# A change to a kernel

A Trainium2 kernel in raw Bass. Each change is traced through the code before it is run; then its result is given, and at the end why.

## The inputs

From the reference program:

~~~python
D_MODEL = 1024
BATCH = 1
SEQ = 256
DEPTH = 1
DEC_BATCH = 1
DEC_SEQ = 1024
PAST_LEN = 256
GRID_W = 64
HEAD_DIM = 64
D_A = 512
H_A = D_A // HEAD_DIM
D_B = 512
H_B = D_B // HEAD_DIM
R_DECAY = 64
R_ICLR = 64
R_GATE = 128
WIN_ROWS = 8
WIN_COLS = 16
D_FF = 2816
N_MOD = 6
D_IN = 3 * D_A + R_DECAY + R_ICLR + R_GATE + 3 * D_B + 2 * D_MODEL
EPS = 1e-6
GN_EPS = 64e-5
DECAY_SCALE = 0.606531
NEG_INF = -1e30
Q_BLOCK = 128
ATTN_SCALE = HEAD_DIM ** -0.5
kernel_name = "hybrid_rwkv7_natten_prefix_denoise_step"
_drawn_inputs = setup_inputs
def setup_inputs(seed: int = 0) -> dict:
    key = jax.random.key(seed)
    ks = jax.random.split(key, 31)
    nrm = lambda i, shape, scale=1.0: scale * jax.random.normal(ks[i], shape, jnp.float32)
    conv_center = jnp.array([0.0, 1.0, 0.0], jnp.float32)[None, :, None]
    return {
        'x_prompt': nrm(0, (BATCH, SEQ, D_MODEL)),
        'x_sample': nrm(1, (DEC_BATCH, DEC_SEQ, D_MODEL)),
        'c': nrm(2, (DEC_BATCH, D_MODEL)),
        'cache_k': nrm(3, (DEC_BATCH, DEPTH, H_B, PAST_LEN, HEAD_DIM)),
        'cache_v': nrm(4, (DEC_BATCH, DEPTH, H_B, PAST_LEN, HEAD_DIM)),
        'state_rwkv': nrm(5, (DEC_BATCH, DEPTH, 2, H_A, HEAD_DIM, HEAD_DIM), 0.5),
        'c_ctx': nrm(6, (D_MODEL,)),
        'norm1_g': 1.0 + nrm(7, (DEPTH, D_MODEL), 0.02),
        'norm2_g': 1.0 + nrm(8, (DEPTH, D_MODEL), 0.02),
        'w_ada': nrm(9, (DEPTH, D_MODEL, N_MOD * D_MODEL), 0.5 * D_MODEL ** -0.5),
        'b_ada': nrm(10, (DEPTH, N_MOD * D_MODEL), 0.01),
        'w_in': nrm(11, (DEPTH, D_MODEL, D_IN), D_MODEL ** -0.5),
        'conv_rkv': conv_center + nrm(12, (DEPTH, 3, 3 * D_A), 0.3),
        'decay_w0': nrm(13, (DEPTH, 2, D_A), 0.5),
        'decay_up': nrm(14, (DEPTH, 2, R_DECAY, D_A), 0.5 * R_DECAY ** -0.5),
        'iclr_a0': nrm(15, (DEPTH, 2, D_A), 0.5),
        'iclr_up': nrm(16, (DEPTH, 2, R_ICLR, D_A), 0.5 * R_ICLR ** -0.5),
        'gate_up': nrm(17, (DEPTH, R_GATE, D_A), R_GATE ** -0.5),
        'k_k': 0.85 + nrm(18, (DEPTH, D_A), 0.1),
        'k_a': 1.0 + nrm(19, (DEPTH, D_A), 0.1),
        'r_k': nrm(20, (DEPTH, H_A, HEAD_DIM), 0.5),
        'gn_w': 1.0 + nrm(21, (DEPTH, D_A), 0.02),
        'gn_b': nrm(22, (DEPTH, D_A), 0.01),
        'rel_bias': nrm(23, (DEPTH, H_B, 2 * WIN_ROWS - 1, 2 * WIN_COLS - 1), 0.5),
        'w_out_a': nrm(24, (DEPTH, D_A, D_MODEL), D_A ** -0.5),
        'w_out_b': nrm(25, (DEPTH, D_B, D_MODEL), D_B ** -0.5),
        'w_out': nrm(26, (DEPTH, D_MODEL, D_MODEL), D_MODEL ** -0.5),
        'w_ffn_up': nrm(27, (DEPTH, D_MODEL, 2 * D_FF), D_MODEL ** -0.5),
        'conv_ffn': conv_center + nrm(28, (DEPTH, 3, D_FF), 0.3),
        'w_ffn_down': nrm(29, (DEPTH, D_FF, D_MODEL), D_FF ** -0.5),
        'norm_f_g': 1.0 + nrm(30, (D_MODEL,), 0.02),
    }
def setup_inputs(seed=0):
    import zlib
    import numpy as np
    out = dict(_drawn_inputs(seed))
    spreads = {}
    factors = {'cache_k': 52.024,
     'cache_v': 43.92,
     'state_rwkv': 8.0,
     'norm2_g': 8.0,
     'k_k': 11.069,
     'gn_w': 33.308,
     'gn_b': 63.964,
     'rel_bias': 58.749,
     'norm_f_g': 2.749}
    for name, (base, spread) in spreads.items():
        noise = np.random.default_rng([zlib.crc32(name.encode()), seed]).standard_normal(out[name].shape)
        drawn = base * np.exp(spread * noise) if base else spread * noise
        out[name] = __import__('jax').numpy.asarray(drawn.astype(out[name].dtype))
    for name, factor in factors.items():
        out[name] = (out[name] * factor).astype(out[name].dtype)
    return out
~~~

## The kernel

This version passes the check below. Parts that the changes do not touch are left out, as marked.

~~~python
import concourse.bass as bass
from concourse import mybir
from concourse.alu_op_type import AluOpType as ALU
from contextlib import ExitStack, contextmanager
import numpy as np
F32 = mybir.dt.float32
F32R = mybir.dt.float32r
ACT = mybir.ActivationFunctionType
AX = mybir.AxisListType
P = 128
D = 1024
KB = D // P
CTX, LAT = 256, 1024
T = CTX + LAT
# ... lines 15 to 20 left out
ROWS = LAT // GRID
# ... lines 22 to 47 left out
        at, n = CONSTS[name]
# ... lines 49 to 60 left out
    before = [s < t, s > t]
# ... lines 62 to 76 left out
class Steps:
# ... lines 78 to 84 left out
    def link(self, ins):
        self.step(ins)
        self.settle()
    @contextmanager
    def loop(self, first, last, per):
        before = self.n
# ... lines 91 to 95 left out
def one_head(view, h):
    return view[64 * h:64 * h + 64]
def build(nc, dram):
    ctx = ExitStack()
    with ctx:
        def sem(name):
            return ctx.enter_context(nc.semaphore(name))
        WORDS = 53200
        MEMORY_AT = -(-nc.sbuf_base // 32) * 32
        placed = []
        PS = ctx.enter_context(nc.psum_tensor("PS", [P, 8, 512], F32))
        def view(at, *dims, dtype=F32):
            n = int(np.prod(dims))
            assert at + n <= WORDS, (at, dims)
            placed.append(nc.alloc_sbuf_tensor_at(f"buffer{len(placed)}", [P, n], dtype, offset=MEMORY_AT + 4 * at, align_bytes=4))
            v = placed[-1][:, :]
            if len(dims) == 2:
                v = v.rearrange("p (a b) -> p a b", b=dims[1])
            if len(dims) == 3:
                v = v.rearrange("p (a b c) -> p a b c", b=dims[1], c=dims[2])
            return v
        class Space:
            def __init__(self, at):
                self.at = at
            def __call__(self, *dims, dtype=F32):
                v = view(self.at, *dims, dtype=dtype)
# ... lines 122 to 126 left out
        mod = keep(48, 2)
# ... lines 128 to 151 left out
        RING = WORDS - 6 * KB * P
        ring = Space(RING)
        raw = [ring(KB, P) for _ in range(2)]
        hi, lo = [None, None], [None, None]
        for s in range(2):
            hi[s], lo[s] = ring(KB, P, dtype=F32R), ring(KB, P, dtype=F32R)
        s1 = Space(FREE)
        hH = s1(KB, T, dtype=F32R)
        ybT = s1(NP, T)
        AFTER_YB = s1.at
        LO_AT = AFTER_YB + 12 * T
        h_full = view(LO_AT, KB, T)
        hL = view(LO_AT, KB, T, dtype=F32R)
        UPPER = LO_AT + KB * T
        x10 = s1(TB, D)
        diag = s1(TB, P)
        sq = s1(2, D)
        assert s1.at <= LO_AT
        s2 = Space(AFTER_YB)
        qkv_lo = view(s2.at, 3, KB, P, dtype=F32R)
        qkv_ring = s2(3, KB, P)
        NU = 4 + ROWS
        qbd = s2(NU, P)
        kT = s2(T)
        vtok = s2(TB, P)
        vodd = s2(TB - 3, P)
        kctok = s2(2, P)
        kcT = s2(CTX)
# ... lines 180 to 185 stand in the diff
        rowstat = s2(3, 3)
        assert s2.at <= LO_AT
        s2 = Space(UPPER)
        pT = [pT, view(s2.at, 6, P)]
        val_T = s2(T)
        qkv_hi = s2(3, KB, P, dtype=F32R)
# ... lines 192 to 201 stand in the diff
        ada_in = [sem(f"ada_in{s}") for s in range(4)]
        ada_used = sem("ada_used")
        sumsq_done = sem("sumsq_done")
        diag_ready = sem("diag_ready")
        cond_ready = sem("cond_ready")
        mod_done = sem("mod_done")
        gsc_ready = sem("gsc_ready")
        h_done = sem("h_done")
        h_rounded, h_split = sem("h_rounded"), sem("h_split")
        qkv_split = sem("qkv_split")
        h_out_a, h_out_d = sem("h_out_a"), sem("h_out_d")
        act_steps, dve_steps, pool_steps = (sem(n) for n in ("act_steps", "dve_steps", "pool_steps"))
        qkv_in = [sem(f"qkv_in{s}") for s in range(3)]
        cache_in = [sem(f"cache_in{s}") for s in range(3)]
        proj_done = sem("proj_done")
        proj_out_a, proj_out_d = sem("proj_out_a"), sem("proj_out_d")
        vodd_in = sem("vodd_in")
        newkv_out = sem("newkv_out")
        scored = sem("scored")
        win_out, ctx_out = sem("win_out"), sem("ctx_out")
        max_ready, exp_done, recip_ready, p_ready = (sem(n) for n in ("max_ready", "exp_done", "recip_ready", "p_ready"))
        pt_done = sem("pt_done")
        pt_out_a, pt_out_d = sem("pt_out_a"), sem("pt_out_d")
        o_done, o_out = sem("o_done"), sem("o_out")
        zeroed = sem("zeroed")
        PROJ = 16
        PROJ_A, PROJ_D = 10, 6
        def unit_window(u):
            r = u - 4
            r0 = min(max(r - WIN_R // 2, 0), ROWS - WIN_R)
            return r0, (r0 - r + WIN_R - 1) * 64
        def unit_keys(u):
            if u < 4:
                return [(vtok, 0), (vtok, 1)]
            r0, _ = unit_window(u)
            src = [(vtok, 2 + r0 // 2 + b) for b in range(4)] if r0 % 2 == 0 else \
# ... lines 238 to 244 stand in the diff
        kk = s3(NP, T)
        KK_AT = LO_AT
        ya = s3(NP, T)
        assert s3.at == UPPER
        xwa = s3(T)
        SXG_AT = s3.at
        sxg = s3(T)
        assert s3.at <= RING
        codes = view(WORDS - 4 * NP * P, 2, 2, NP * P)
        w3 = Space(FREE + KB * T)
        ZP = T + 3
        zpad = w3(2, ZP)
        convt = w3(ZP - 2)
        w3 = Space(FREE + KB * T)
        kksq = w3(2, T)
        inv_tok = w3(TB, 8)
        norm8 = w3(T)
        sd_tok = view(WORDS - TB * 8, TB, 8)
        wk = Space(FREE)
        AR = wk(2, NP, 192)
        GB = wk(2, NP, 192)
        GK = wk(2, NP, 192)
        Bt = wk(2, NP, P)
        Kt = wk(2, NP, P)
        Vt = wk(2, NP, P)
        Q = wk(2, NP, P)
        S = wk(2, NP, P)
# ... lines 272 to 288 left out
        assert wk.at <= WORDS - 4 * NP * P, wk.at
# ... lines 290 to 322 left out
        hL4 = view(FREE + KB * T, KB, T, dtype=F32R)
        yb4 = view(KK_AT, NP, T)
        mix = view(FREE + 2 * KB * T, KB, T)
        mixL = view(FREE + 2 * KB * T, KB, T, dtype=F32R)
        assert FREE + 3 * KB * T == LO_AT
        gates = view(UPPER, 2, T)
        mixH = view(FREE, KB, T, dtype=F32R)
        x_again = view(FREE + KB * T, TB, D)
        X1_AT = KK_AT + 4
        x1 = view(X1_AT, KB, T)
        x1sq = view(UPPER + 4, T)
        x1sq_sum = view(UPPER + 4 + T, T)
        assert UPPER + 4 + 2 * T <= RING
        diag2 = view(FREE + 2 * KB * T, TB, P)
        h2H = view(FREE, KB, T, dtype=F32R)
        h2_scaled_x = view(FREE + KB * T, KB, T)
        h2L = view(FREE + KB * T, KB, T, dtype=F32R)
        s5 = Space(FREE + 2 * KB * T)
        factH = s5(3, T, dtype=F32R)
        factL = view(s5.at, 3, T, dtype=F32R)
# ... lines 343 to 348 left out
        y_tok = view(FREE, 4, D)
        y_sq = view(FREE + 4 * D, D)
        gain_f = view(FREE + 5 * D, D)
        tstat = view(FREE + 6 * D, 2, TB)
# ... lines 353 to 371 left out
        xt_done, xt_out, x1_out = (sem(n) for n in ("xt_done", "xt_out", "x1_out"))
        x1sq_ready, x1sq_added, ms_done, ms_ready, diag2_ready, rs_done, h2_scaled, h2_rounded, h2_ready = (
            sem(n) for n in ("x1sq_ready", "x1sq_added", "ms_done", "ms_ready", "diag2_ready", "rs_done", "h2_scaled",
                             "h2_rounded", "h2_ready"))
        u_copied, uconv_ready, gelu_ready, fact_ready, fact_rounded, fact_split, down_out = (
            sem(n) for n in ("u_copied", "uconv_ready", "gelu_ready", "fact_ready", "fact_rounded", "fact_split",
                             "down_out"))
        gain_in, yt_done, yss_ready, y_ready = (sem(n) for n in ("gain_in", "yt_done", "yss_ready", "y_ready"))
        y_stored = [sem(f"y_stored{s}") for s in range(4)]
        block = ctx.enter_context(nc.Block())
        @block.sync
        def _(sp):
            sp.dma_start(cst, dram["consts"]).then_inc(consts_in, 16)
            sp.dma_start(prm, dram["params"]).then_inc(consts_in, 16)
            sp.dma_start(cond_raw.rearrange("p c k -> p (c k)"), dram["cond"].to_broadcast([P, 2 * D])).then_inc(consts_in, 16)
            def load_first(q):
                if q >= 4:
                    sp.wait_ge(ada_used, 2 * q - 6)
                sp.dma_start(ada_first[:, q % 4, :].rearrange("p (a k) -> p a k", k=D),
                             dram["w_ada"][2 * q:2 * q + 2].rearrange("a p k -> p a k")).then_inc(ada_in[q % 4], 16)
            for q in range(2):
                load_first(q)
            for b in range(TB):
                sp.dma_start(x10[:, b, :], dram["x"][b]).then_inc(x_in[b], 16)
                if b in (3, 6):
# ... lines 397 to 405 stand in the diff
                for s, col in enumerate((B_Q, B_K, B_V)):
# ... lines 407 to 412 stand in the diff
                for hh in range(2):
                    rb = dram["rel"]
# ... lines 415 to 422 stand in the diff
                sp.dma_start(vodd[64:128, :, :], vtok[0:64, 3:3 + nodd, :]).then_inc(vodd_in, 16)
                sp.wait_ge(proj_out_d, i * PROJ_D + PROJ_D)
                sp.dma_start(dram["new_k"][bass.ds(i, 1)].rearrange("a b s c -> s (a b) c"), newk[:, :, :]).then_inc(newkv_out, 16)
                sp.dma_start(dram["new_v"][bass.ds(i, 1)].rearrange("a b s c -> s (a b) c"), vtok[:, 0:2, :]).then_inc(newkv_out, 16)
                if first:
                    sp.wait_ge(h_split, KB)
# ... lines 429 to 436 stand in the diff
            def load_tile(s, src, split=None):
                if split is not None:
                    sp.wait_ge(w_split, split)
                sp.dma_start(raw[s].rearrange("p k n -> p (k n)"), src).then_inc(w_in[s], 16)
            def w_in_block(idx):
                return dram["w_in"][bass.ds(idx, 1)].rearrange("a p n -> p (a n)")
            sp.wait_ge(proj_done, (NP - 1) * PROJ + 1 + 12)
            for s in range(2):
                load_tile(s, w_in_block(s))
            sp.wait_ge(o_out, NP * 2 * NU)
            sp.dma_start(dram["yb_kept"], ybT.rearrange("p j t -> p (j t)")).then_inc(yb_kept, 16)
            with sp.Fori(1, RKV_TILES // 2) as i:
                for s in range(2):
                    load_tile(s, w_in_block(i * 2 + s), i * 2 + (s - 1))
            sp.wait_ge(w_used, RKV_TILES)
            sp.dma_start(codes[:, :, :, :].rearrange("p q d n -> p (q d n)"), dram["codes"]).then_inc(state_in, 16)
            sp.wait_ge(z_out, 14)
            sp.dma_start(dram["sxg_kept"], sxg).then_inc(sxg_kept, 16)
            sp.wait_ge(si_zeroed, 1)
            for d in range(2):
                for h in range(2):
                    sp.dma_start(SI[64 * h:64 * h + 64, d, :, 64 * h:64 * h + 64],
                                 dram["state"][d, :, 64 * h:64 * h + 64, :].rearrange("j v k -> v j k")).then_inc(state_in, 16)
            for d in range(2):
                sp.wait_ge(fin_read, d + 1)
                for h in range(2):
                    sp.dma_start(dram["new_state"][d, :, 64 * h:64 * h + 64, :].rearrange("j v k -> v j k"),
# ... lines 464 to 467 left out
            sp.dma_start(gate_w, dram["gate_up"]).then_inc(gate_in, 16)
            sp.dma_start(sxg, dram["sxg_kept"]).then_inc(gate_in, 16)
            sp.dma_start(yb4.rearrange("p j t -> p (j t)"), dram["yb_kept"]).then_inc(yb_again, 16)
            def load_mix(n, first):
                for q, (gate, out) in enumerate(((B_GA, "w_oa"), (B_GB, "w_ob"))):
# ... lines 473 to 475 left out
                    sp.dma_start(raw[1][:, 0:NP, :].rearrange("p k n -> p (k n)"),
                                 dram[out][bass.ds(n, 1)].rearrange("a p n -> p (a n)")).then_inc(w_in[1], 16)
# ... lines 478 to 480 left out
            for n in range(KB):
                if n == 1:
                    sp.wait_ge(mix_mm, 2 * KB)
                load_tile(n % 2, dram["w_o"][n], WO_TILE + n - (0 if n < 2 else 1))
                if n == 1:
                    sp.wait_ge(w_used, WO_TILE)
                    for b in range(TB):
                        sp.dma_start(x_again[:, b, :], dram["x"][b]).then_inc(x_in[b], 16)
            def load_up(i, odd):
                tile, _ = up_at(i, odd)
                for s in range(2):
                    load_tile(s, dram["w_up"][bass.ds(i * 2 + (odd + s * FB), 1)].rearrange("a p n -> p (a n)"), tile + (s - 1))
            def load_down(i):
                tile, _ = down_at(i)
                for s in range(2):
                    load_tile(s, dram["w_down"][bass.ds(i * 2 + (s - 2), 1)].rearrange("a p n -> p (a n)"), tile + (s - 1))
# ... lines 497 to 504 left out
            sp.dma_start(gain_f, dram["norm_f"].to_broadcast([P, D])).then_inc(gain_in, 16)
            for b in range(TB):
                sp.wait_ge(y_ready, b + 1)
                sp.dma_start(dram["y"][b], y_tok[:, b % 4, :]).then_inc(y_stored[b % 4], 16)
# ... lines 509 to 513 left out
        def _(pe):
# ... lines 515 to 523 left out
                    if k >= 2:
                        pe.wait_ge(h_out_a if g == 1 else h_out_d, (k - 1) if g == 1 else 2 * (k - 2) + (1 if g == 0 else 2))
                    for b in range(t0 // P, (t0 + n) // P):
                        ins = mm(PS[:, bank, b * P - t0:b * P - t0 + P], x10[:, b, k * P:(k + 1) * P], diag[:, b, :],
                                 start=True, stop=True)
                    ins.then_inc(h_done, 1)
            pe.wait_ge(h_out_a, KB)
            pe.wait_ge(h_out_d, 2 * KB)
            pe.wait_ge(h_split, KB)
            pe.wait_ge(mod_done, 1)
            mm(PS[:, 0, 0:64], ident, ident[:, 0:64], start=True, stop=True).then_inc(proj_done, 1)
            mm(PS[:, 0, 0:64], ident, ident[:, 0:64], start=True, stop=True).then_inc(o_done, 1)
            def attention(i):
                def project(s, g):
                    t0, n = SEGS[g]
                    for k in range(KB):
                        ins = split_mm(PS[:, (0, 3, 2)[s] + g, 0:n], qkv_hi[:, s, k, :], qkv_lo[:, s, k, :],
                                       hH[:, k, t0:t0 + n], hL[:, k, t0:t0 + n], k == 0, k == KB - 1)
                    return ins
                pe.wait_ge(qkv_split, i * 3 + 1)
                for g in range(3):
                    ins = project(0, g)
                    ins.then_inc(proj_done, 1)
                pe.wait_ge(qkv_split, i * 3 + 2)
                for g in range(3):
# ... lines 549 to 554 stand in the diff
                pe.wait_ge(cache_in[0], i * 16 + 16)
                pe.wait_ge(proj_out_a, i * PROJ_A + 2)
                for b in range(2):
                    ins = pe.transpose(PS[:, 1, b * P:(b + 1) * P], kctok[:, b, :], ident)
                ins.then_inc(proj_done, 1)
                pe.wait_ge(qkv_split, i * 3 + 3)
                for n, (bank, ready, at) in enumerate([(2, proj_out_a, i * PROJ_A + 3), (3, proj_out_d, i * PROJ_D + 1),
                                                       (4, proj_out_d, i * PROJ_D + 2)]):
                    pe.wait_ge(ready, at)
                    project(2, n).then_inc(proj_done, 1)
                pe.wait_ge(proj_out_d, i * PROJ_D + 3)
                for b in range(2):
                    ins = pe.transpose(PS[:, 5, b * P:(b + 1) * P], kT[:, b * P:(b + 1) * P], ident)
                ins.then_inc(proj_done, 1)
                pe.wait_ge(proj_out_a, i * PROJ_A + 7)
                for n in range(3):
                    for b in range(4 * n, min(4 * n + 4, TB)):
                        ins = pe.transpose(PS[:, 2 + n, (b % 4) * P:(b % 4 + 1) * P], val_T[:, b * P:(b + 1) * P], ident)
                    ins.then_inc(proj_done, 1)
                pe.wait_ge(proj_out_a, i * PROJ_A + PROJ_A)
                pe.wait_ge(proj_out_d, i * PROJ_D + PROJ_D)
                pe.wait_ge(cache_in[1], i * 16 + 16)
                for t in range(NU + 3):
                    if t < NU:
                        u, bank = t, 2 * (t % 2)
                        if u >= 2:
                            pe.wait_ge(ctx_out, i * NU + (u - 1))
# ... lines 582 to 589 left out
                    if 2 <= t < NU + 2:
                        u = t - 2
                        nb = 2 if u < 4 else 6
                        pe.wait_ge(p_ready, i * NU + u + 1)
                        if u >= 1:
                            pe.wait_ge(pt_out_a, i * NU + u)
# ... lines 596 to 602 left out
                    if t >= 3:
                        u = t - 3
                        nb = 2 if u < 4 else 6
                        pe.wait_ge(pt_out_a, i * NU + u + 1)
                        if u >= 4:
                            pe.wait_ge(pt_out_d, i * ROWS + (u - 3))
                        if u >= 1:
                            pe.wait_ge(o_out, i * 2 * NU + 2 * u)
# ... lines 611 to 614 left out
                        ins.then_inc(o_done, 1)
                pe.wait_ge(o_out, i * 2 * NU + 2 * NU)
            with pe.Fori(0, NP) as i:
                attention(i)
            pe.wait_ge(o_out, NP * 2 * NU)
# ... lines 620 to 669 left out
            def code_products(e, at):
                for q in range(2):
                    for j in range(NP):
                        ins = mm(PS[:, 0, (q * NP + j) * C:(q * NP + j + 1) * C], codes[:, q, e, j * P:(j + 1) * P],
                                 xwa[:, bass.ds(at, C)], start=True, stop=True)
# ... lines 675 to 738 left out
            def seq_y(n, d, half):
# ... lines 740 to 742 left out
                for j in (2 * half, 2 * half + 1):
# ... lines 744 to 747 left out
                if half == 1:
                    ins.then_inc(y_done, 1)
            def seq_state(n, d, half):
                for j in (2 * half, 2 * half + 1):
# ... lines 752 to 754 left out
                if half == 1:
# ... lines 756 to 782 left out
            for half in range(2):
                seq_y(NUNIT - 1, 1, half)
                seq_state(NUNIT - 1, 1, half)
# ... lines 786 to 969 left out
        def _(act):
            A = Steps(act, act_steps)
            act.wait_ge(consts_in, 48)
            A.link(act.activation(cond_sig, cond_raw, ACT.Sigmoid))
# ... lines 974 to 979 left out
            act.activation(tokstat[:, 1, :], tokstat[:, 0, :], ACT.Sqrt, bias=eps_c[:, 0:1], scale=1.0 / D) \
# ... lines 981 to 986 left out
            for k in range(KB):
                act.wait_ge(h_done, 3 * k + 2)
                act.activation(h_full[:, k, 256:768], PS[:, 3 * (k % 2) + 1, :], ACT.Identity,
                               bias=mod[:, k, 1:2], scale=gsc1[:, k, 1:2]).then_inc(h_out_a, 1)
# ... lines 991 to 993 left out
            def attention(i):
# ... lines 995 to 1011 left out
                for t in range(NU + 3):
                    if t < NU:
                        u, bank = t, 2 * (t % 2)
                        act.wait_ge(scored, i * NU + u + 1)
                        if u >= 3:
                            act.wait_ge(pt_done, i * NU + u - 2)
                        act.activation(scr[:, u % 3, 512:768], PS[:, bank + 1, 0:256], ACT.Copy, scale=SCALE) \
                            .then_inc(ctx_out, 1)
                    if 1 <= t <= NU:
                        u = t - 1
                        lo = 512 if u < 4 else 0
                        act.wait_ge(recip_ready, i * NU + u + 1)
                        act.activation(scr[:, u % 3, lo:768], scr[:, u % 3, lo:768], ACT.Copy,
                                       scale=rowstat[:, u % 3, 2:3]).then_inc(p_ready, 1)
                    if 2 <= t < NU + 2:
                        u = t - 2
                        nb = 2 if u < 4 else 4
                        act.wait_ge(pt_done, i * NU + u + 1)
                        if u >= 2:
                            act.wait_ge(o_done, i * NU + u)
                        act.activation(pT[u % 2][:, 0:nb, :].rearrange("p b n -> p (b n)"), PS[:, 4, 0:nb * P], ACT.Copy) \
                            .then_inc(pt_out_a, 1)
                    if t < NU:
                        u = t
                        lo = 512 if u < 4 else 0
                        act.wait_ge(max_ready, i * NU + u + 1)
# ... lines 1038 to 1089 left out
            def act_values(n, e, at):
                if not (isinstance(n, int) and n == 0):
                    act.wait_ge(tr_done, n * 3)
                A.step(act.activation(BD_V[0:64, :, 0:64], vT[0:64, :, bass.ds(at, C)], ACT.Copy))
                act.activation(BD_V[64:128, :, 64:128], vT[64:128, :, bass.ds(at, C)], ACT.Copy).then_inc(vt_ready, 1)
# ... lines 1095 to 1194 left out
            act.activation(tokstat[:, 0, :], PS[:, 6, 0:TB], ACT.Sqrt, bias=eps_c[:, 0:1], scale=1.0 / D).then_inc(ms_ready, 1)
            for g, (t0, m) in enumerate(SEGS):
                c = 0 if g == 0 else 1
                for k in range(KB):
                    act.wait_ge(h2_scaled, g * KB + k + 1)
                    act.activation(h2H[:, k, t0:t0 + m], h2_scaled_x[:, k, t0:t0 + m], ACT.Identity,
                                   bias=mod[:, 24 + k, c:c + 1]).then_inc(h2_rounded, 1)
# ... lines 1202 to 1225 left out
            for b in range(TB):
# ... lines 1227 to 1229 left out
                else:
                    act.wait_ge(yss_ready, 2 * b)
                banks = PS[:, 2 * (b % 4):2 * (b % 4) + 2, :].rearrange("p a n -> p (a n)")
                act.activation(y_sq, banks, ACT.Square, accum_out=tstat[:, 0, b:b + 1]).then_inc(yss_ready, 1)
                act.wait_ge(yss_ready, 2 * b + 1)
                act.activation(tstat[:, 1, b:b + 1], tstat[:, 0, b:b + 1], ACT.Sqrt, bias=eps_c[:, 0:1], scale=1.0 / D) \
                    .then_inc(yss_ready, 1)
        @block.vector
        def _(dve):
            V = Steps(dve, dve_steps)
            stt, tt, ts = dve.scalar_tensor_tensor, dve.tensor_tensor, dve.tensor_scalar
            dve.memset(eps_c[:, 0:1], EPS).then_inc(zeroed, 1)
            V.step(dve.memset(eps_c[:, 1:2], GN_EPS))
            dve.wait_ge(act_steps, 1)
            tt(silu, cond_sig, cond_raw, ALU.mult).then_inc(cond_ready, 1)
            dve.wait_ge(cond_ready, 1)
            def ada_product(dst, c, src, spare):
                return dve.tensor_tensor_reduce(spare, src, silu[:, c, :], 1.0, 0.0, ALU.mult, ALU.add, dst[:, c:c + 1])
            for n in range(ADA_FIRST):
                if n == 11:
                    dve.wait_ge(sumsq_done, TB + 1)
                    V.link(dve.reciprocal(tokstat[:, 1, :], tokstat[:, 1, :]))
                    for b in range(TB):
                        ts(diag[:, b, :], ident, tokstat[:, 1, b:b + 1], None, ALU.mult).then_inc(diag_ready, 1)
# ... lines 1254 to 1261 stand in the diff
            def scale_with_gain(dst, blk, gain, ev):
                V.link(ts(dst[:, :, :], mod[:, blk:blk + KB, :], 1.0, None, ALU.add))
                tt(dst[:, :, :], dst[:, :, :], par(gain).unsqueeze(2).to_broadcast([P, KB, 2]), ALU.mult) \
                    .then_inc(ev, 1)
            mod_blocks(0, ADA_FIRST)
            dve.wait_ge(mod_done, 1)
            scale_with_gain(gsc1, 8, "norm1", gsc_ready)
            dve.wait_ge(gsc_ready, 1)
            def rest_of_h(k):
                dve.wait_ge(h_rounded, k + 1)
                tt(hL[:, k, :], h_full[:, k, :], hH[:, k, :], ALU.subtract).then_inc(h_split, 1)
            for k in range(KB):
                for g in (0, 2):
                    t0, n = SEGS[g]
                    dve.wait_ge(h_done, 3 * k + g + 1)
                    c = 0 if g == 0 else 1
                    ts(h_full[:, k, t0:t0 + n], PS[:, 3 * (k % 2) + g, 0:n], gsc1[:, k, c:c + 1], mod[:, k, c:c + 1],
                       ALU.mult, ALU.add).then_inc(h_out_d, 1)
                if k >= 1:
# ... lines 1281 to 1286 stand in the diff
                for n, (bank, d0, nd) in enumerate([(6, 0, 8), (0, 8, 7)]):
                    dve.wait_ge(proj_done, i * PROJ + 1 + 7 + n)
                    part = bias[:, d0:d0 + nd, :]
                    V.link(tt(part, PS[:, bank, 0:nd * 64].rearrange("p (d c) -> p d c", c=64),
                              win_ok.unsqueeze(1).to_broadcast([P, nd, 64]), ALU.mult))
                    tt(part, part, win_neg.unsqueeze(1).to_broadcast([P, nd, 64]), ALU.add).then_inc(proj_out_d, 1)
                dve.wait_ge(proj_done, i * PROJ + 1 + 13)
                dve.wait_ge(newkv_out, i * 32 + 16)
                dve.tensor_copy(newk[:, :, :].rearrange("p b n -> p (b n)"), PS[:, 5, 0:256]).then_inc(proj_out_d, 1)
                dve.wait_ge(proj_out_d, i * PROJ_D + PROJ_D)
                for t in range(NU + 3):
                    if 1 <= t <= NU:
                        u = t - 1
                        dve.wait_ge(exp_done, i * NU + u + 1)
                        dve.reciprocal(rowstat[:, u % 3, 2:3], rowstat[:, u % 3, 1:2]).then_inc(recip_ready, 1)
                    if t < NU:
                        u, bank = t, 2 * (t % 2)
                        lo = 512 if u < 4 else 0
                        dve.wait_ge(ctx_out, i * NU + u + 1)
                        if u >= 4:
                            _, b0 = unit_window(u)
                            stt(scr[:, u % 3, 0:512], PS[:, bank, :], SCALE,
                                bias[:, b0 // 64:b0 // 64 + 8, :].rearrange("p d c -> p (d c)"), ALU.mult, ALU.add) \
                                .then_inc(win_out, 1)
                            dve.wait_ge(win_out, i * ROWS + u - 3)
                        if u >= 3:
                            dve.wait_ge(p_ready, i * NU + u - 2)
                        dve.tensor_reduce(rowstat[:, u % 3, 0:1], scr[:, u % 3, lo:768], AX.X, ALU.max, negate=True) \
                            .then_inc(max_ready, 1)
                    if 2 <= t < NU + 2:
                        u = t - 2
                        if u >= 4:
                            dve.wait_ge(pt_done, i * NU + u + 1)
                            dve.wait_ge(o_done, i * NU + u)
                            dve.tensor_copy(pT[u % 2][:, 4:6, :].rearrange("p b n -> p (b n)"), PS[:, 5, 0:256]).then_inc(pt_out_d, 1)
                    if t >= 3:
                        u = t - 3
                        dve.wait_ge(o_done, i * NU + u + 2)
                        for h in range(2):
# ... lines 1326 to 1343 stand in the diff
            scale_with_gain(gsc2, 32, "norm2", gsc_ready)
            dve.wait_ge(gsc_ready, 2)
            def conv_taps(name, idx, tap):
                at = PARAMS[name][0]
                return prm[:, bass.ds(idx * 3 + (at + tap), 1)]
            def conv(idx, s):
                dve.wait_ge(z_out, idx + 1)
                V.link(ts(convt, zpad[:, s % 2, 1:ZP - 1], conv_taps("conv_rkv", idx, 1), None, ALU.mult))
                V.link(stt(convt, zpad[:, s % 2, 0:ZP - 2], conv_taps("conv_rkv", idx, 0), convt, ALU.mult, ALU.add))
                dst = rkv[:, bass.ds(idx, 1), :].rearrange("p a t -> p (a t)")
                V.step(stt(dst[:, 0:CTX], zpad[:, s % 2, 2:CTX + 2], conv_taps("conv_rkv", idx, 2), convt[:, 0:CTX],
                           ALU.mult, ALU.add))
                stt(dst[:, CTX:T], zpad[:, s % 2, CTX + 3:ZP], conv_taps("conv_rkv", idx, 2), convt[:, CTX + 1:T + 1],
                    ALU.mult, ALU.add).then_inc(conv_done, 1)
                dve.wait_ge(conv_done, idx + 1)
            for s in range(4):
                conv(s, s)
            with V.loop(1, 3, 12) as i:
                for s in range(4):
                    conv(i * 4 + s, s)
            dve.wait_ge(w_used, RKV_TILES)
            dve.wait_ge(h_kept, 32)
            for j in range(NP):
                ts(kk[:, j, :], kTr[:, j, :], par("k_k", j), None, ALU.mult).then_inc(kkraw_ready, 1)
            dve.wait_ge(norm_ready, 1)
            V.link(ts(inv_tok, inv_tok, 1e-12, None, ALU.max))
# ... lines 1370 to 1385 left out
            def decay_sums(n, e, at):
# ... lines 1387 to 1389 left out
                V.link(dve.tensor_tensor_scan(out.rearrange("p j t -> p (j t)"), RESET, sg.rearrange("p j t -> p (j t)"),
# ... lines 1391 to 1393 left out
                else:
                    V.link(tt(e0, cs[:, :, C - 1:C].to_broadcast([P, NP, C]), cs, ALU.subtract))
                    tt(e1, e0, sg, ALU.add).then_inc(e_ready, 1)
                V.link(stt(TMP, SG[:, 1, :, :], -1.0, par("k_a").unsqueeze(2).to_broadcast([P, NP, C]), ALU.add, ALU.mult))
                V.link(stt(TMP, TMP, 1.0, kTr[:, :, bass.ds(at, C)], ALU.add, ALU.mult))
            def key_operands(n, e):
# ... lines 1400 to 1403 left out
                for h in range(2):
                    r, c = slice(64 * h, 64 * h + 64), slice(64 * h, 64 * h + 64)
                    V.step(tt(BD_B[r, :, c], BK[r, :, :], PX[r, 2, :, :], ALU.mult))
                    V.step(tt(BD_K[r, :, c], TMP[r, :, :], PX[r, 2, :, :], ALU.mult))
            def operands(n, e, at):
                for h in range(2):
                    r, c = slice(64 * h, 64 * h + 64), slice(64 * h, 64 * h + 64)
                    V.step(stt(AR[r, e, :, c], kk[r, :, bass.ds(at, C)], -1.0, PX[r, 0, :, :], ALU.mult, ALU.mult))
                V.step(tt(AR[:, e, :, P:192], rT[:, :, bass.ds(at, C)], PX[:, 1, :, :], ALU.mult))
                end = C - 1 if e == 0 else 0
                dve.tensor_copy(PEND[:, e, :].unsqueeze(2), PX[:, 1, :, end:end + 1]).then_inc(front_done, 1)
                V.settle()
            def dve_half(n, d, seq, front, y_at):
                e = 1 - d
                for q, dst in enumerate((GB, GK)):
# ... lines 1419 to 1422 left out
                    if q == 0:
                        dve.wait_ge(gram_out, n * 4 + 2)
                        V.link(tt(Q[:, d, :, :], GB[:, d, :, 0:P],
# ... lines 1426 to 1442 left out
            def dve_seq(n, d, at):
                dve.wait_ge(y_done, n + 1)
                yc = ya[:, :, bass.ds(at, C)]
# ... lines 1446 to 1448 left out
                V.link(tt(s, s, PS[:, 6, :].rearrange("p (j v) -> p j v", v=P), ALU.add))
# ... lines 1450 to 1464 left out
            with V.loop(1, NC_CTX, OPS_PAIR) as i:
# ... lines 1466 to 1470 left out
            with V.loop(NC_CTX + 1, NC - 1, OPS_PAIR) as i:
# ... lines 1472 to 1489 left out
            for j in range(NP):
# ... lines 1491 to 1495 left out
                V.link(stt(ya[:, j, :], ya[:, j, :], par("gn_b", j), vT[:, j, :], ALU.add, ALU.add))
# ... lines 1497 to 1502 left out
            def mix_products(n, meanwhile=()):
                out = mix[:, bass.ds(n, 1), :].rearrange("p a t -> p (a t)")
                for q, dst in enumerate((out, gates[:, 1, :])):
# ... lines 1506 to 1510 left out
                    for g, (t0, m) in enumerate(SEGS):
                        ins = tt(dst[:, t0:t0 + m], gates[:, q, t0:t0 + m], PS[:, 3 + g, 0:m], ALU.mult)
                        if g < 2:
                            V.step(ins)
# ... lines 1515 to 1521 left out
            with V.loop(1, KB - 1, 4) as n:
# ... lines 1523 to 1526 left out
            for n in range(KB):
                dve.wait_ge(w_used, WO_TILE + n + 1)
                for g, (t0, m) in enumerate(SEGS):
                    c = 0 if g == 0 else 1
                    ts(x1[:, n, t0:t0 + m], PS[:, 3 * (n % 2) + g, 0:m], mod[:, 16 + n, c:c + 1], None, ALU.mult) \
# ... lines 1532 to 1537 left out
            V.link(dve.reciprocal(tokstat[:, 1, :], tokstat[:, 0, :]))
# ... lines 1539 to 1543 left out
            for at in range(len(parts) + LAG):
# ... lines 1545 to 1551 left out
                if at >= LAG:
# ... lines 1553 to 1556 left out
                    stt(h2L[:, k, t0:t0 + m], h2_scaled_x[:, k, t0:t0 + m], mod[:, 24 + k, c:c + 1],
                        h2H[:, k, t0:t0 + m], ALU.add, ALU.subtract).then_inc(h2_ready, 1)
            def ffn_values(i, odd, slot):
# ... lines 1560 to 1565 left out
                V.link(ts(u, upad[:, odd, 1:ZP - 1], conv_taps("conv_ffn", f, 1), None, ALU.mult))
                V.link(stt(u, upad[:, odd, 0:ZP - 2], conv_taps("conv_ffn", f, 0), u, ALU.mult, ALU.add))
                V.link(stt(u[:, 0:CTX], upad[:, odd, 2:CTX + 2], conv_taps("conv_ffn", f, 2), u[:, 0:CTX],
# ... lines 1569 to 1573 left out
                for g, (t0, m) in enumerate(SEGS):
                    ins = tt(fact[:, slot, t0:t0 + m], u[:, t0:t0 + m], PS[:, 3 + g, 0:m], ALU.mult)
                    if g < 2:
                        V.step(ins)
                    else:
                        ins.then_inc(fact_ready, 1)
            def ffn_adds(i):
                _, used = down_at(i)
                for n in range(KB):
# ... lines 1583 to 1585 left out
                    for g, (t0, m) in enumerate(SEGS):
                        c = 0 if g == 0 else 1
                        ins = stt(x1[:, n, t0:t0 + m], PS[:, 3 * (n % 2) + g, 0:m], mod[:, 40 + n, c:c + 1],
                                  x1[:, n, t0:t0 + m], ALU.mult, ALU.add)
                        if g < 2:
                            V.step(ins)
# ... lines 1592 to 1594 left out
                ffn_values(i, 0, even_slot)
                ffn_adds(i)
                ffn_values(i, 1, 0)
            dve.wait_ge(pad_zeroed, 2)
            ffn_values(0, 0, 1)
            ffn_values(0, 1, 0)
            ffn_turn(1, 2)
            ffn_turn(2, 1)
            with V.loop(1, (NG - 1) // 2, 52) as j:
                ffn_turn(j * 2 + 1, 2)
                ffn_turn(j * 2 + 2, 1)
            ffn_adds(NG)
            dve.wait_ge(down_out, NG * KB)
            dve.wait_ge(gain_in, 16)
            for b in range(TB):
                dve.wait_ge(yss_ready, 2 * b + 2)
                V.link(dve.reciprocal(tstat[:, 1, b:b + 1], tstat[:, 1, b:b + 1]))
                if b >= 4:
                    dve.wait_ge(y_stored[b % 4], 16 * (b // 4))
                banks = PS[:, 2 * (b % 4):2 * (b % 4) + 2, :].rearrange("p a n -> p (a n)")
                stt(y_tok[:, b % 4, :], banks, tstat[:, 1, b:b + 1], gain_f, ALU.mult, ALU.mult).then_inc(y_ready, 1)
        @block.gpsimd
        def _(pool):
            G = Steps(pool, pool_steps)
            pool.wait_ge(h_done, 3 * KB)
# ... lines 1620 to 1626 stand in the diff
                    pool.tensor_tensor(qkv_lo[:, s, :, :], qkv_ring[:, s, :, :], qkv_hi[:, s, :, :],
                                       ALU.subtract).then_inc(qkv_split, 1)
            def split_tile(s, loads, used, src=None):
                src = raw[s] if src is None else src
                pool.wait_ge(w_in[0 if src is raw[0] else 1], loads * 16)
                if used is not None:
                    pool.wait_ge(w_used, used)
                G.link(pool.tensor_tensor(hi[s], src, ones_tile, ALU.mult))
                pool.tensor_tensor(lo[s], src, hi[s], ALU.subtract).then_inc(w_split, 1)
            pool.wait_ge(ada_used, 48)
            for s in range(2):
                split_tile(s, 1, None)
            pool.wait_ge(yb_kept, 16)
            pool.memset(zpad[:, :, :], 0.0).then_inc(pad_zeroed, 1)
            with G.loop(1, RKV_TILES // 2, 2) as i:
                for s in range(2):
                    split_tile(s, i + 1, i * 2 + (s - 1))
            pool.wait_ge(w_used, RKV_TILES)
            pool.wait_ge(h_kept, 32)
            pool.memset(SI[:, :, :, :], 0.0).then_inc(si_zeroed, 1)
            pool.memset(ya[:, :, :], 0.0).then_inc(scan_zeroed, 1)
            pool.wait_ge(kk_ready, 3 * NP)
            pool.memset(AR[:, :, :, :], 0.0).then_inc(scan_zeroed, 1)
            for bd in (BD_B, BD_K, BD_V):
                G.step(pool.memset(bd, 0.0))
# ... lines 1652 to 1657 left out
            def pool_keys(n, at):
# ... lines 1659 to 1661 left out
                pool.tensor_tensor(BK, kk[:, :, bass.ds(at, C)], SG[:, 1, :, :], ALU.mult).then_inc(bk_ready, 1)
# ... lines 1663 to 1686 left out
            h_again_from = dram["h_kept"].rearrange("p (k t) -> p k t", t=T)
# ... lines 1688 to 1748 left out
def kernel(**inputs):
# ... lines 1750 to 1752 left out
    one = {k: a[k][0] for k in ("w_ada", "b_ada", "w_in", "conv_rkv", "decay_w0", "decay_up", "iclr_a0", "iclr_up",
# ... lines 1754 to 1762 left out
        at, n = PARAMS[name]
# ... lines 1764 to 1778 left out
    ins = {
        "consts": constants(),
        "params": params,
        "x": np.concatenate([a["x_prompt"][0], a["x_sample"][0]]).reshape(TB, P, D),
        "w_ada": one["w_ada"].T.reshape(48, P, D),
        "cond": np.concatenate([a["c_ctx"], a["c"][0]]).reshape(1, 2 * D),
# ... lines 1785 to 1792 left out
        "norm_f": a["norm_f_g"].reshape(1, D),
# ... lines 1794 to 1798 left out
    outs = {"y": (TB, P, D), "new_k": (NP, 2, P, P), "new_v": (NP, 2, P, P), "new_state": (2, NP, P, HD)}
    nc = _bacc.Bacc("TRN2", target_bir_lowering=False, num_devices=1)
    arrays, dram = {}, {}
    for name, v in ins.items():
        arrays[f"in_{name}"] = np.ascontiguousarray(v)
        dram[name] = nc.dram_tensor(f"in_{name}", v.shape, mybir.dt.from_np(v.dtype), kind="ExternalInput").ap()
    for name, shape in outs.items():
        dram[name] = nc.dram_tensor(f"out_{name}", shape, F32, kind="ExternalOutput").ap()
    dram["start"] = nc.dram_tensor("start", (1, 64), F32).ap()
    dram["h_kept"] = nc.dram_tensor("h_kept", (P, 2 * KB * T), F32).ap()
    dram["sxg_kept"] = nc.dram_tensor("sxg_kept", (P, T), F32).ap()
    dram["yb_kept"] = nc.dram_tensor("yb_kept", (P, NP * T), F32).ap()
    build(nc, dram)
    r = _run(nc, [arrays], core_ids=[0]).results[0]
    y = r["out_y"].reshape(1, T, D)
# ... lines 1814 to 1817 left out
~~~

## The check

Each version is built for the chip and then run in the instruction-level simulator with its race detector on. The run must end, and the outputs must be finite and agree with the reference within bounds. A version can fail by a data race, a semaphore race, a deadlock, NaN or inf, wrong values, a read of memory that it has not written, or a refusal by the build. The simulator fills memory that was never written with NaN and refuses most reads of bytes that still belong to an earlier tile.

## Change 1, to the kernel above

~~~diff
--- before.py
+++ after.py
@@ -180,6 +180,7 @@
         vctok = s2(2, P)
         bias_flipped = s2(NDR, 64)
         bias = s2(NDR, 64)
+        SCR_AT = s2.at
         scr = s2(3, 768)
         pT = s2(6, P)
         newk = s2(2, P)
@@ -192,10 +193,10 @@
         assert s2.at <= WORDS - 4 * D
         ada_first = view(LO_AT, 4, 2 * D)
         cond_raw = view(LO_AT + 8 * D, 2, D)
-        ada_ring = view(WORDS - 4 * D, 2, D)
+        ada_ring = [view(WORDS - 4 * D, D), view(WORDS - 3 * D, D), view(SCR_AT, D), view(SCR_AT + D, D)]
         silu = view(WORDS - 2 * D, 2, D)
         mod_pair = view(LO_AT - 16, 8, 2)
-        ada_products = [view(UPPER, D), view(s2.at - 3 * KB * P, D)]
+        ada_spare = view(UPPER, D)
         cond_sig = view(UPPER + D, 2, D)
         consts_in = sem("consts_in")
         x_in = [sem(f"x_in{b}") for b in range(TB)]
@@ -238,7 +239,6 @@
                   [(vodd, (r0 - 1) // 2 + b) for b in range(4)]
             return src + [(vctok, 0), (vctok, 1)]
         ADA_FIRST, ADA_PAIR = 16, 8
-        ADA_AT = 3
         s3 = Space(AFTER_YB)
         rkv = s3(12, T)
         rT, kTr, vT = rkv[:, 0:4, :], rkv[:, 4:8, :], rkv[:, 8:12, :]
@@ -397,9 +397,10 @@
                     load_first(b // 3 + 1)
             for q in range(4, ADA_FIRST // 2):
                 load_first(q)
-            def load_ada(n, s):
-                sp.wait_ge(ada_used, n - 1)
-                sp.dma_start(ada_ring[:, s, :], dram["w_ada"][bass.ds(n, 1)].rearrange("a p n -> p (a n)")).then_inc(ada_in[s], 16)
+            def load_ada(i, s):
+                sp.wait_ge(ada_used, i * ADA_PAIR + (ADA_FIRST + s - 3))
+                sp.dma_start(ada_ring[s % 4], dram["w_ada"][bass.ds(i * ADA_PAIR + (ADA_FIRST + s), 1)]
+                             .rearrange("a p n -> p (a n)")).then_inc(ada_in[s % 4], 16)
             sp.wait_ge(h_done, 3 * KB)
             sp.dma_start(dram["start"], ident[0:1, 0:64]).then_inc(newkv_out, 16)
             def attention(i, first=False):
@@ -407,6 +408,8 @@
                     sp.wait_ge(proj_done, i * PROJ + 1)
                     sp.dma_start(qkv_ring[:, s].rearrange("p k n -> p (k n)"),
                                  dram["w_in"][bass.ds(i + col, 1)].rearrange("a p n -> p (a n)")).then_inc(qkv_in[s], 16)
+                for s in range(2):
+                    load_ada(i, s)
                 sp.wait_ge(o_done, i * NU + 1)
                 sp.dma_start(kctok, dram["ck"][bass.ds(i, 1)].rearrange("a b s c -> s (a b) c")).then_inc(cache_in[0], 16)
                 sp.dma_start(vctok, dram["cv"][bass.ds(i, 1)].rearrange("a b s c -> s (a b) c")).then_inc(cache_in[1], 16)
@@ -415,8 +418,8 @@
                     win = rb[bass.ds(i * (2 * NDR * NDC) + hh * NDR * NDC, 1)]
                     src = bass.AP(win.tensor, win.offset, [[1, 64], [NDC, NDR], [1, 64]])
                     sp.dma_start(one_head(bias_flipped, hh), src).then_inc(cache_in[2], 16)
-                for s in range(2):
-                    load_ada(i * ADA_PAIR + (ADA_FIRST + s), s)
+                for s in range(2, ADA_PAIR):
+                    load_ada(i, s)
                 sp.wait_ge(proj_out_a, i * PROJ_A + PROJ_A)
                 nodd = TB - 3
                 sp.dma_start(vodd[0:64, :, :], vtok[64:128, 2:2 + nodd, :]).then_inc(vodd_in, 16)
@@ -429,8 +432,6 @@
                     for part, kept in enumerate((hH, hL)):
                         sp.dma_start(dram["h_kept"][:, part * KB * T:(part + 1) * KB * T],
                                      kept.bitcast(F32).rearrange("p k t -> p (k t)")).then_inc(h_kept, 16)
-                for s in range(2, ADA_PAIR):
-                    load_ada(i * ADA_PAIR + (ADA_FIRST + s), s % 2)
             attention(0, first=True)
             with sp.Fori(1, NP) as i:
                 attention(i)
@@ -549,6 +550,7 @@
                     ins = project(1, g)
                     ins.then_inc(proj_done, 1)
                 pe.wait_ge(cache_in[2], i * 32 + 32)
+                pe.wait_ge(ada_used, i * ADA_PAIR + (ADA_FIRST + ADA_PAIR))
                 mm(PS[:, 6, 0:512], flip, bias_flipped[:, 0:8, :], start=True, stop=True).then_inc(proj_done, 1)
                 pe.wait_ge(proj_out_a, i * PROJ_A + 1)
                 mm(PS[:, 0, 0:448], flip, bias_flipped[:, 8:NDR, :], start=True, stop=True).then_inc(proj_done, 1)
@@ -1254,8 +1256,8 @@
                 q, half = n // 2, ada_first[:, n // 2 % 4, n % 2 * D:(n % 2 + 1) * D]
                 if n % 2 == 0:
                     dve.wait_ge(ada_in[q % 4], 16 * (q // 4 + 1))
-                V.link(ada_product(mod[:, n, :], 0, half, ada_products[0]))
-                ada_product(mod[:, n, :], 1, half, ada_products[0]).then_inc(ada_used, 1)
+                V.link(ada_product(mod[:, n, :], 0, half, ada_spare))
+                ada_product(mod[:, n, :], 1, half, ada_spare).then_inc(ada_used, 1)
                 dve.wait_ge(ada_used, n + 1)
             def mod_blocks(a, b):
                 tt(mod[:, a:b, :], mod[:, a:b, :], par("b_ada")[:, a:b].unsqueeze(2).to_broadcast([P, b - a, 2]), ALU.add).then_inc(mod_done, 1)
@@ -1281,6 +1283,14 @@
                     rest_of_h(k - 1)
             rest_of_h(KB - 1)
             def attention(i):
+                dve.wait_ge(o_done, i * NU + 1)
+                for s in range(ADA_PAIR):
+                    dve.wait_ge(ada_in[s % 4], i * 32 + (32 + (s // 4 + 1) * 16))
+                    spare = PS[:, 6:8, :].rearrange("p a n -> p (a n)")
+                    V.link(ada_product(mod_pair[:, s, :], 0, ada_ring[s % 4], spare))
+                    ada_product(mod_pair[:, s, :], 1, ada_ring[s % 4], spare).then_inc(ada_used, 1)
+                    dve.wait_ge(ada_used, i * ADA_PAIR + (ADA_FIRST + s + 1))
+                V.link(dve.tensor_copy(mod[:, bass.ds(i * ADA_PAIR + ADA_FIRST, ADA_PAIR), :], mod_pair))
                 for g, (t0, n) in enumerate(SEGS):
                     dve.wait_ge(proj_done, i * PROJ + 1 + 4 + g)
                     dve.tensor_copy(kT[:, t0:t0 + n], PS[:, 3 + g, 0:n]).then_inc(proj_out_d, 1)
@@ -1326,18 +1336,9 @@
                             dst = ybT[:, bass.ds(i, 1), u * 64:(u + 1) * 64].rearrange("p a t -> p (a t)")
                             dve.tensor_copy(dst[64 * h:64 * h + 64], PS[64 * h:64 * h + 64, 6, 64 * h:64 * h + 64]) \
                                 .then_inc(o_out, 1)
-                    if ADA_AT <= t < ADA_AT + 2 * ADA_PAIR:
-                        s, c = (t - ADA_AT) // 2, (t - ADA_AT) % 2
-                        if c == 0:
-                            dve.wait_ge(ada_in[s % 2], i * (ADA_PAIR // 2 * 16) + (32 + (s // 2 + 1) * 16))
-                            V.link(ada_product(mod_pair[:, s, :], 0, ada_ring[:, s % 2, :], ada_products[1]))
-                        else:
-                            ada_product(mod_pair[:, s, :], 1, ada_ring[:, s % 2, :], ada_products[1]) \
-                                .then_inc(ada_used, 1)
-                            dve.wait_ge(ada_used, i * ADA_PAIR + (ADA_FIRST + s + 1))
-                V.link(dve.tensor_copy(mod[:, bass.ds(i * ADA_PAIR + ADA_FIRST, ADA_PAIR), :], mod_pair))
             with V.loop(0, NP, 3 + ADA_PAIR) as i:
                 attention(i)
+                dve.wait_ge(o_out, i * (2 * NU) + 2 * NU)
             dve.wait_ge(ada_used, 48)
             mod_blocks(ADA_FIRST, 48)
             dve.wait_ge(mod_done, 2)
@@ -1620,7 +1621,6 @@
             pool.wait_ge(consts_in, 48)
             G.link(pool.memset(qbd[:, :, :], 0.0))
             with G.loop(0, NP, 3) as i:
-                pool.wait_ge(ada_used, i * ADA_PAIR + ADA_FIRST)
                 for s in range(3):
                     pool.wait_ge(qkv_in[s], i * 16 + 16)
                     G.link(pool.tensor_tensor(qkv_hi[:, s, :, :], qkv_ring[:, s, :, :], ones_tile, ALU.mult))
~~~

### Trace

1. The hunks in order.
 - (a) Names `SCR_AT`, the start of `scr`.
 - (b) `ada_ring` becomes four views: slots 0 and 1 at `WORDS-4D` and `WORDS-3D`, slots 2 and 3 at `SCR_AT` and `SCR_AT+D`. The spare at `UPPER` stays as `ada_spare`, and the one over `qkv_hi` goes.
 - (c) `ADA_AT` goes.
 - (d) `load_ada(i, s)` has a new wait on `ada_used` and uses `ada_in[s % 4]`.
 - (e) Loads 0 and 1 move ahead of the cache loads.
 - (f) Loads 2 to 7 follow the cache loads.
 - (g) The late loads go.
 - (h) PE waits on `ada_used` before the bank 6 bias matmul.
 - (i) The first phase uses the renamed spare.
 - (j) All eight products and the `mod` copy move to the start of DVE's `attention`, with banks 6 and 7 as spare output.
 - (k) The in-loop products go, and a wait on `o_out` ends each iteration.
 - (l) Pool loses its `ada_used` wait.

2. Space of slots 2 and 3. `scr = s2(3, 768)` is 2304 words and the two slots take 2048, so they end 256 words inside `scr`, before `pT`. Offsets from AFTER_YB, with NU = 20 and NDR = 15: 3072 + 2560 + 1280 + 1280 + 896 + 256 + 256 + 256 + 960 + 960 = 11776 = SCR_AT. The end of `s2` is 11776 + 2304 + 768 + 256 + 9 = 15113, and `mod_pair` starts at 15360 - 16 = 15344. `mod_pair` is therefore clear of `scr` and `rowstat`, and the early writes hit nothing.

3. Who held slots 2 and 3 before i=0? In `s1`, `x10` ends at 10240, `diag` at 11520 and `sq` at 13568, so the slots (11776 to 13824) lie over `sq`. SP loads them after `sp.wait_ge(h_done, 3 * KB)` and `sp.wait_ge(o_done, i * NU + 1)`. Those follow `diag_ready`, which follows `sumsq_done`, TB + 1. Writes to `sq` as a square scratch end there. Closed, as far as printed lines show its users.

4. Slot reuse. Load s of trip i needs the product of s-4, index 8i+16+s-4, which is finished at `ada_used` = 8i+13+s. The wait is `i * ADA_PAIR + (ADA_FIRST + s - 3)`, the same number. Checks: i=0, s=0 gives 13; s=7 gives 20; i=1, s=0 gives 21, which is product s=4 of trip 0; i=3, s=7 gives 44.

5. Completion counts on `ada_in`. The first phase does q = 0..7, two per semaphore, so 32 each. Each trip adds two per semaphore, 32. The DVE wait is `i * 32 + (32 + (s // 4 + 1) * 16)`: i=0, s=0 gives 48; s=4 gives 64; i=1, s=0 gives 80; i=3, s=7 gives 160. Could two loads share a semaphore in flight, the hazard the Trainium skill's DMA page describes for increments by 16? The change of phase on `ada_in[0]`: last use q=4 covers n=8,9, done at 10, and load 0 waits 13. On `ada_in[3]`: q=7 covers 14,15, and load 3 waits 16. In steady state the wait of step 4 means the earlier load was consumed. No overlap.

6. Slots 2 and 3 against `scr` of trip i-1. SP waits `o_done` at i*NU+1; for i=1 that is 21, the initial matmul plus 20 units. Unit 19's o matmul follows `pt_out_a`, which follows `pt_done` of the transposes that read `scr`. Those follow `p_ready`, ACT's last write, which follows `recip_ready`, `exp_done` and `max_ready`, DVE's last read. Every accessor is in that semaphore chain. Closed by `sp.wait_ge(o_done, i * NU + 1)`.

7. The other direction: can `scr` of trip i be written while a slot is still in use? ACT writes `scr[:, u % 3, 512:768]` after `scored`. PE scores only after passing `pe.wait_ge(ada_used, i * ADA_PAIR + (ADA_FIRST + ADA_PAIR))`, 24 at i=0 and 48 at i=3. That count needs all eight products, hence the loads they waited for. DVE's own `scr` writes are later still. Each `scr` row is rewritten over `lo:768` before it is reduced, so stale weights are never read.

8. Slots 0 and 1 are loaded before the `o_done` wait. Their words WORDS-4D to WORDS-2D lie above `s2.at <= WORDS - 4 * D` and below `silu`. Later they are `hi[0]` and `lo[0]`, written by Pool only after `pool.wait_ge(ada_used, 48)`. Clear.

9. PSUM banks 6 and 7. DVE writes 1024 fp32 words there. A collision of two engines on one bank and quadrant is an error by the Trainium skill's PSUM page. PE during this time: projection 0 on banks 0 to 2, projection 1 on 3 to 5. The bank 6 bias matmul stands behind the new `ada_used` wait. The o matmuls of trip i-1 wrote bank 6, and DVE waits `dve.wait_ge(o_done, i * NU + 1)`. DVE's own copies out of bank 6 are finished through `dve.wait_ge(o_out, i * (2 * NU) + 2 * NU)`; two per unit makes 40 at i=0. The printed ACT lines of the attention read banks 0 to 4 only. The lines of PE and ACT left out could name bank 7 in scoring, but scoring also lies behind step 7's wait and ahead of `o_done`.

10. Legality of the product. Inputs are `ada_ring[s % 4]` and `silu`, both SBUF from partition 0; output fp32 in PSUM, which VectorE may write; accumulator in SBUF. The output spans two banks. The one-bank limit belongs to matmul; the final stage already reads two merged banks from DVE and ACT, but no printed line writes two. The Trainium skill does not give a limit for a VectorE write, so a small doubt remains about the build.

11. Same-engine order on DVE. The first product is in `V.link`, so the second write of the spare and `mod_pair` follows it settled. Then `ada_used` is waited for before the next s. The copy to `mod` is linked. Steps per trip: eight products, one copy, two bias links, 11 = `3 + ADA_PAIR`. The loop constant holds.

12. Pool's removed wait. It protected `qkv_hi` from the old spare at `s2.at - 3 * KB * P`, which is exactly `qkv_hi`. That spare is gone. What remains below is `cond_sig`, UPPER+1024 to UPPER+3072, against `qkv_hi` from UPPER+1280. Its read ends before `cond_ready`, and Pool's `h_done` of 24 depends on evacuations that need `mod_done` and so `cond_ready`. `ada_spare` ends at UPPER+1024 and `val_T` overlaps it, but the first phase is over by then. For i≥1, `qkv_in` follows `proj_done` of i*16+1, so PE has finished with the old halves.

13. Deadlock? DVE needs `o_done` i*NU+1, which PE gives at the end of trip i-1 (or initially), then loads 0 to 7. SP before load 4 waits only on `proj_done` i*16+1, that `o_done`, and DVE's own product 0. SP's `proj_out_a` wait comes after load 7. PE's wait for `ada_used` needs SP and DVE, neither of which waits on trip i's PE work. PE waits `cache_in[2]`, issued before load 2. At the end of trip i-1 DVE's `o_out` wait is met by its own copies. No cycle; initially DVE's `o_done` of 1 follows `h_split`, which DVE has already issued.

14. Weighing. Values are the same products in the same order, and `mod` blocks 16 to 47 are full before `dve.wait_ge(ada_used, 48)`. The riskiest new access is the DMA into slots 2 and 3 over `scr`, closed by `o_done` on one side and PE's new `ada_used` wait on the other. The two-bank PSUM output is the remaining doubt. The forecast is that the version passes.

Verdict before the run: it passes the check (chance of passing: 87 in 100).

### Result

The version passed the check. It also gave the right result on a Trainium2 chip.

## Why change 1 passed

A near version failed with a data race:

~~~text
RaceCondition: Single-core race (core 0)
WRITE(PS) without proper synchronization with prior op READ(PS) which is DVE instruction #257, but this WRITE is only synchronized with DVE instructions through #256.
Prior Instruction I-8623 : DVE TensorCopy out=[dt.float32@buffer14_63_set:R[DVE_tmp_8628][[5120, 64], [1, 64]]] in=[dt.float32@PS_set+3072:[[4096, 64], [1, 64]]]  update:S[o_out]++1
[cut]
~~~

From that version to this one:

~~~diff
--- before.py
+++ after.py
@@ -1339,4 +1339,5 @@
             with V.loop(0, NP, 3 + ADA_PAIR) as i:
                 attention(i)
+                dve.wait_ge(o_out, i * (2 * NU) + 2 * NU)
             dve.wait_ge(ada_used, 48)
             mod_blocks(ADA_FIRST, 48)
~~~

The weak point is the spare output at `PS[:, 6:8, :]`. DVE writes it at the start of trip i+1, while trip i ended with DVE copying bank 6 into `ybT`. `dve.wait_ge(o_done, i * NU + 1)` covers PE's matmuls, but not DVE's last copies. Before unit 19's matmul PE waits `o_out` for `2 * u`, which is 38 in trip 0, so `o_done` proves the copies through unit 18 and leaves unit 19's two open. PE's own wait for 40 orders PE, not DVE's product. The added `dve.wait_ge(o_out, i * (2 * NU) + 2 * NU)` waits for all 40.

The near version lacks only that line. Its message names a `TensorCopy` that reads `PS_set+3072` (6 × 512, bank 6) and increments `o_out`. It says the write is synchronized only through #256, one short of the copy, #257. The start 3072 without the 64 columns of `h` = 1 points to unit 19's first copy. The message does not name the writer; it is likely the next trip's first `ada_product`. The rule, that DVE queue order does not order these two accesses, comes from the message. The Trainium skill's VectorE page says a same-engine read-after-write is unsafe without a semaphore; this case is a write after a read.

The trace in hindsight. The forecast was right. Step 9 decided it: it took the new spare in banks 6 and 7 and closed DVE's own copies with the `o_out` wait, 40 at i=0. It did not count that `o_done` alone covers only 38. The space sums (11776, 15113, 15344), the `ada_used` waits (13, 20, 21, 44) and the `ada_in` waits (48, 64, 80, 160) recount as written. The result settles step 10's doubt for this form: the two-bank DVE write builds and gives the right result on the chip. Steps 3 and 9 rested partly on left-out lines, for the users of `sq` and for bank 7; step 14 ranked the DMA over `scr` as riskiest, while the near version failed at bank 6.

To carry over. When scratch output is moved into a PSUM bank that the same engine read at the end of the previous loop trip, count which of those reads the existing waits prove complete. A wait on the matmuls that filled the bank may leave the last copies out of it open.
